# A change to a kernel

A Trainium2 kernel in raw Bass. Each change is traced through the code before it is run; then its result is given, and at the end why.

## The inputs

From the reference program:

~~~python
D_MODEL = 1024
BATCH = 1
SEQ = 512
DEPTH = 2
N_META = 16
BLOCK = 128
WINDOW = 128
RET_HEADS = 8
RET_QK_DIM = D_MODEL // 16
RET_V_DIM = D_MODEL // 8
ATT_Q_HEADS = 8
ATT_KV_HEADS = 2
ATT_GROUP = ATT_Q_HEADS // ATT_KV_HEADS
ATT_HEAD_DIM = D_MODEL // 16
ROPE_DIM = ATT_HEAD_DIM // 4
ROPE_THETA = 500000.0
XPOS_THETA = 10000.0
D_FF = 4 * D_MODEL
EPS = 1e-6
NEG_INF = -1e30
RET_QK = RET_HEADS * RET_QK_DIM
RET_V = RET_HEADS * RET_V_DIM
ATT_Q = ATT_Q_HEADS * ATT_HEAD_DIM
ATT_KV = ATT_KV_HEADS * ATT_HEAD_DIM
SPLITS = (RET_QK, RET_QK, RET_V, RET_V, ATT_Q, ATT_KV, ATT_KV, D_MODEL, D_MODEL)
D_IN = sum(SPLITS)
DEPTH_2 = 1
CHUNK = 64
MEM_LEN = 256
CONV_W = 4
GDN_HEADS = 4
GDN_DK = 128
GDN_DV = 128
GDN_QK = GDN_HEADS * GDN_DK
GDN_VD = GDN_HEADS * GDN_DV
LRU_DIM = D_MODEL // 2
LRU_BLOCKS = 8
LRU_BW = LRU_DIM // LRU_BLOCKS
LRU_C = 8.0
MIX_DIM = GDN_VD + LRU_DIM
IN_SPLITS = (3 * GDN_QK, GDN_VD, GDN_HEADS, GDN_HEADS, LRU_DIM, LRU_DIM)
XA_HEADS = 4
def setup_inputs(seed=0):
    out = dict(first_inputs(seed))
    for name, value in second_inputs(seed + 1).items():
        if name != "x":
            out[name + "_2"] = value
    return out
def setup_inputs(seed=0):
    import zlib
    import numpy as np
    out = dict(_drawn_inputs(seed))
    spreads = {}
    factors = {'attn_sink': 8.0,
     'gdn_norm_w_2': 5.519,
     'lru_conv_b_2': 5.298,
     'lru_ba_2': 8.0,
     'lru_bx_2': 8.0,
     'norm_xattn_w_2': 8.0,
     'norm_mem_w_2': 8.0,
     'norm_ffn_w_2': 10.461}
    for name, (base, spread) in spreads.items():
        noise = np.random.default_rng([zlib.crc32(name.encode()), seed]).standard_normal(out[name].shape)
        drawn = base * np.exp(spread * noise) if base else spread * noise
        out[name] = __import__('jax').numpy.asarray(drawn.astype(out[name].dtype))
    for name, factor in factors.items():
        out[name] = (out[name] * factor).astype(out[name].dtype)
    return out
~~~

## The kernel

This version passes the check below. Parts that the changes do not touch are left out, as marked.

~~~python
import concourse.bass as bass
from concourse import mybir
from contextlib import ExitStack
D, TT, NM = 1024, 528, 16
C_OFF, N = {}, 0
for _n, _w in [("ident", 128), ("ones", 128), ("onesm", 128), ("eps", 1), ("iota", 128),
               ("cosR", 528), ("sinR", 528), ("cosA", 528), ("sinA", 528), ("rel", 928),
               ("mA", 416), ("mB", 272), ("mC", 144), ("sel", 4)]:
    C_OFF[_n] = (N, _w)
    N += _w
C_W = N
C_S = 513
# ... lines 13 to 26 left out
        self.name, self.sem, self.n, self.known, self.seen = name, sem, 0, known, seen
    def tick(self, *event):
        self.n += 1
        if event:
            self.mark(*event)
        return 1
    def mark(self, *event):
        self.seen[self.name, event] = self.n
    def at(self, *event):
        return self.known.get((self.name, event), 1)
# ... lines 37 to 63 left out
def program(nc, A, out, known, seen):
    F, U32, FR = mybir.dt.float32, mybir.dt.uint32, mybir.dt.float32r
    ALU, ACT, AX = mybir.AluOpType, mybir.ActivationFunctionType, mybir.AxisListType
    MUL, ADD, SUB, MAX, MIN = ALU.mult, ALU.add, ALU.subtract, ALU.max, ALU.min
    ctx = ExitStack()
    with ctx:
        MH = ctx.enter_context(nc.sbuf_tensor("MH", [128, MHW], F))
        PSM = ctx.enter_context(nc.psum_tensor("PSM", [128, 8, 512], F))
        RAW = ctx.enter_context(nc.sbuf_tensor("RAW", [128, 3 * 1024], F))
        PARTS = ctx.enter_context(nc.sbuf_tensor("PARTS", [128, 4 * 2048], FR))
        with nc.sbuf_tensor("UF", [128, 16 * TT], F) as UF:
            pass
        UX = ctx.enter_context(nc.sbuf_tensor("UX", [128, 16 * TT], FR))
        with nc.sbuf_tensor("CN", [128, C_W - C_S], F) as CN:
# ... lines 78 to 80 left out
            with (nc.sbuf_tensor("SG", [128, 16 * TT], F) as SG,
                  nc.sbuf_tensor("GOH", [128, 8 * TT], FR) as GOH,
                  nc.sbuf_tensor("GOL", [128, 8 * TT], FR) as GOL,
                  nc.sbuf_tensor("TM", [128, 3248], F) as TM,
                  nc.sbuf_tensor("OA", [128, 8 * TT], FR) as OA):
                pass
            with (nc.sbuf_tensor("HD", [128, 16 * TT], FR) as HD,
                  nc.sbuf_tensor("FY", [128, 8 * TT], F) as FY,
                  nc.sbuf_tensor("FT", [128, 7 * TT], F) as FT):
                pass
            with (nc.sbuf_tensor("HD2", [128, 16 * TT], F),
                  nc.sbuf_tensor("XL", [128, 8 * TT], FR) as XL):
                pass
        with (nc.sbuf_tensor("AB", [128, 128], FR) as AB,
              nc.sbuf_tensor("M", [128, STAGE - 128], F) as M):
            pass
        with nc.sbuf_tensor("LOW", [128, ME_OFF], F):
            with nc.sbuf_tensor("ME", [128, 4096], FR) as ME:
                pass
        with (nc.sbuf_tensor("AC", [128, 3 * 1024], FR) as AC,
              nc.sbuf_tensor("MQ", [128, STAGE - 3072], F) as MQ):
            pass
        with nc.sbuf_tensor("CH", [128, 3 * 1024], F) as CH:
            pass
        with nc.sbuf_tensor("LOWH", [128, HO_OFF], F):
            with nc.sbuf_tensor("HO", [128, 8192], FR) as HO:
                pass
# ... lines 108 to 115 stand in the diff
        def ring(name, bufs):
            return Ring(name, bufs, (T, V, S, G), known, seen)
        con_in, cn_in, mem_in, ab_in, keys_in, out_done = (
            sem(n) for n in ("con_in", "cn_in", "mem_in", "ab_in", "keys_in", "out_done"))
        h_in = [sem(f"h_in{k}") for k in range(8)]
        con2_in = sem("con2_in")
# ... lines 122 to 129 stand in the diff
            q.mark("end", tag)
        def after_all(e, tag):
            for q in (T, V, S, G):
                e.wait_ge(q.sem, q.at("end", tag))
        at = [0]
        def place(n):
            a = at[0]
            at[0] += n
            assert at[0] <= STAGE, at[0]
            return a
# ... lines 140 to 143 left out
        T2 = 512
# ... lines 145 to 149 left out
        con = {n: MH[:, oS_ + o:oS_ + o + w] if o < C_S else CN[:, o - C_S:o - C_S + w] for n, (o, w) in C_OFF.items()}
# ... lines 151 to 157 left out
        def pv(b, n, rows=128):
# ... lines 159 to 165 left out
        def gemm(e, b, lhs, rhs, n, rows=128):
# ... lines 167 to 176 left out
        order, first = [], {}
# ... lines 178 to 197 left out
        stream("xq", [A["xattn_wq_2"][c] for c in range(8)])
        stream("xo", [A["xattn_wo_2"][c] for c in range(8)])
        stream("pq", [A["peer_wq_2"][c] for c in range(16)])
        stream("pu", [A["peer_u"][i] for i in range(128)])
        stream("pd", [A["peer_v"][i] for i in range(128)])
        class Halves:
            def __init__(self):
                self.made = {}
# ... lines 206 to 212 stand in the diff
                    for q, v in back:
                        e.wait_ge(q.sem, v)
# ... lines 215 to 232 left out
            def pool(self, e, i):
                p, r = self.parts.of(i), self.raw.of(i)
                e.wait_ge(S.sem, S.at("w", i))
                e.tensor_tensor(p[:, 1536:2048], r[:, 512:1024], p[:, 512:1024].bitcast(F), SUB).then_inc(
                    G.sem, G.tick("w", i))
                self.raw.give(G, i)
# ... lines 239 to 242 left out
        W = Halves()
        def tile_pe(e, event, i, ws, xs, n, rows=128, ready=None, last=True):
# ... lines 245 to 263 left out
        def us(lo=0, n=TT, of=(uh, ul)):
# ... lines 265 to 285 left out
        def norm_act(e, tag, tiles, n, rs, sqs, scale, ready, count=8):
# ... lines 287 to 305 left out
                part(e, b, con["ones"], sqs[k % len(sqs)], n, k, count).then_inc(T.sem, T.tick("ss", tag, k))
# ... lines 307 to 325 left out
                    e.wait_ge(G.sem, G.at("acc", self.tag, j // 7, j % 7 + 1))
# ... lines 327 to 331 left out
                        e.wait_ge(G.sem, G.at("acc", self.tag, h, k - 1))
                    a = self.buf(h, 0)
                    e.tensor_tensor(a, a, self.buf(h, k), ADD).then_inc(G.sem, G.tick("acc", self.tag, h, k))
            def total(self, e, h, b):
                e.wait_ge(G.sem, G.at("acc", self.tag, h, 7))
# ... lines 337 to 341 left out
        at[0] = 0
# ... lines 343 to 405 left out
        def in_pe(e, l):
            i0 = first["in", l]
            def tok(t):
                n, cs, _ = toks()[t]
# ... lines 410 to 443 left out
                        e.wait_ge(G.sem, G.at("acc", ("pre", l), k - 3))
# ... lines 445 to 486 left out
        def in_dve(e, l):
# ... lines 488 to 499 left out
            def sin(r):
                dst, kind, lo = rots(l)[r]
# ... lines 502 to 636 left out
        def ret_pe(e, l):
# ... lines 638 to 704 left out
            def gate(h):
# ... lines 706 to 744 left out
                        e.wait_ge(G.sem, G.at("gated", l, h - 3))
# ... lines 746 to 850 left out
                e.tensor_tensor(oS[h][:, 0:n], oS[h][:, 0:n], gx[h % 3][:, 0:n], MUL).then_inc(G.sem, G.tick("gated", l, h))
# ... lines 852 to 883 left out
        def att_pe(e, l):
# ... lines 885 to 915 left out
                m.then_inc(T.sem, T.tick("at", l, s))
            def values(s):
# ... lines 918 to 920 left out
                if n < 0 or a == 1:
                    _, back = heads_out.take("ao", l, n)
# ... lines 923 to 955 left out
                e.wait_ge(T.sem, T.at("at", l, s - 3))
# ... lines 957 to 1001 left out
                    e.wait_ge(T.sem, T.at("at", l, s - 2))
# ... lines 1003 to 1020 left out
                    e.wait_ge(T.sem, T.at("gate", l, f))
                    e.activation(fv(sg[f][:, 0:m], m), pv(ps.of("gate", l, f), m), ACT.Copy).then_inc(
                        S.sem, S.tick("gate", l, f))
# ... lines 1024 to 1040 left out
                    e.wait_ge(T.sem, T.at("at", l, s - 2))
# ... lines 1042 to 1051 left out
            tile_pe(e, ("gate", l, f), i, W.both(i), us(c0, TT - c0, ux[0]), TT - c0)
# ... lines 1053 to 1166 left out
                    e.wait_ge(G.sem, G.at("acc", ("ffpre", l), k - 3))
# ... lines 1168 to 1225 left out
                    e.wait_ge(G.sem, G.at("acc", ("ffpre", l), k - 1))
                e.tensor_tensor(tm[4][:, 0:n], tm[4][:, 0:n], sqf[(k - 1) % 3][:, 0:n], ADD).then_inc(
                    G.sem, G.tick("acc", ("ffpre", l), k))
# ... lines 1229 to 1241 left out
                e.wait_ge(T.sem, T.at("gate", l, f))
# ... lines 1243 to 1322 left out
                e.wait_ge(G.sem, G.at("acc", tag, k - 3))
# ... lines 1324 to 1328 left out
                    e.wait_ge(G.sem, G.at("acc", tag, k - 1))
                e.tensor_tensor(acc, acc, bufs[(k - 1) % 3], ADD).then_inc(G.sem, G.tick("acc", tag, k))
# ... lines 1331 to 1334 left out
            e.wait_ge(G.sem, G.at("acc", tag, 6))
            e.wait_ge(S.sem, S.at("sq", tag, 7))
            gemm(e, b, [con["ones"]] * 2, [acc, bufs[0]], n).then_inc(T.sem, T.tick("ss", tag))
# ... lines 1338 to 1378 left out
                        e.wait_ge(G.sem, G.at("acc", ("ffpre", l), 7))
                        gemm(e, b, [con["ones"]], [tm[4]], n).then_inc(T.sem, T.tick("ss", ("ffpre", l)))
# ... lines 1381 to 1399 left out
            e.wait_ge(G.sem, G.at("acc", ("ffpost", l), 6))
            e.wait_ge(S.sem, S.at("sq", ("ffpost", l), 7))
            gemm(e, b, [con["ones"]] * 2, [tm[4], sqf[0]], n).then_inc(T.sem, T.tick("ss", ("ffpost", l)))
# ... lines 1403 to 1432 left out
                    e.wait_ge(G.sem, G.at("acc", ("ffpost", l), k - 3))
# ... lines 1434 to 1450 left out
                    e.wait_ge(G.sem, G.at("acc", ("ffpost", l), k - 1))
                e.tensor_tensor(tm[4][:, 0:n], tm[4][:, 0:n], sqf[(k - 1) % 3][:, 0:n], ADD).then_inc(
                    G.sem, G.tick("acc", ("ffpost", l), k))
# ... lines 1454 to 1508 left out
        at[0] = 128
        oq, ok, ov, oz, oxr, ogt = (place(2048) for _ in range(6))
        okt, ovt, owt, ost, oT = place(2048), place(2048), place(2048), place(512), place(10 * 512)
        at[0] = STAGE - 2048 - 416 - C2_W
# ... lines 1513 to 1579 left out
                    gemm(e, b + n, [con["ones"]], [usq[(2 * p + n) % 4]], T2).then_inc(T.sem, T.tick("uss", 2 * p + n))
# ... lines 1581 to 1632 left out
                part(e, b, con["ones"], msq[k], 256, k, 8).then_inc(T.sem, T.tick("ss", "xm", k))
# ... lines 1634 to 1707 left out
            e.activation(tm2, tm2, ACT.Ln, bias=con["ones"][:, 0:1]).then_inc(S.sem, S.tick())
            e.activation(lt[:, 0:4], lt[:, 0:4], ACT.Ln, bias=con["ones"][:, 0:1]).then_inc(S.sem, S.tick("lt"))
# ... lines 1710 to 1974 left out
        def onorm_act(e, t):
# ... lines 1976 to 1980 left out
            e.activation(ors_.rearrange("p (a b) -> p a b", a=2), PSM[:, b:b + 2, :], ACT.Ln, bias=eps,
                         scale=1.0 / 128).then_inc(S.sem, S.tick())
# ... lines 1983 to 2013 left out
        def gdn_pe(e):
            def row(j):
                X, Aa, N1, E = bufs[j]
# ... lines 2017 to 2020 left out
                gemm(e, b, [con["ones"]], [E], T2).then_inc(T.sem, T.tick("row", j))
# ... lines 2022 to 2033 left out
            def first_half(j, n):
                X, Aa, N1, E = bufs[j]
# ... lines 2036 to 2052 left out
            def second_half(j, n):
                X, Aa, N1, E = bufs[j]
# ... lines 2055 to 2110 left out
                m.then_inc(T.sem, T.tick("to", j))
# ... lines 2112 to 2138 left out
        def gdn_dve(e):
            def rows(j):
                X, Aa, N1, E = bufs[j]
                for h in range(4):
                    c = 4 * j + h
                    e.tensor_scalar(hs(E, h), c2["triu"], g[:, c:c + 1], None, MUL).then_inc(V.sem, V.tick("gcol", j))
            def exponents(j):
                X, Aa, N1, E = bufs[j]
# ... lines 2147 to 2149 left out
                    V.sem, V.tick("X", j))
                e.tensor_tensor(hv(N1), c2["negU"].unsqueeze(1).to_broadcast([128, 4, 128]), row, ADD).then_inc(
                    V.sem, V.tick("N", j))
            def systems(j):
                X, Aa, N1, E = bufs[j]
# ... lines 2155 to 2159 left out
                    e.tensor_tensor(hc(Aa[:, o:o + 256])[r], kk[r, :, c], hv(X)[r, :, c], MUL).then_inc(V.sem, V.tick("A", j))
# ... lines 2161 to 2163 left out
            def level(j, n):
                X, Aa, N1, E = bufs[j]
# ... lines 2166 to 2191 left out
                            e.wait_ge(T.sem, T.at("to", j))
# ... lines 2193 to 2220 left out
        def gdn_act(e):
            def rows(j):
                e.wait_ge(V.sem, V.at("N", j))
                e.activation(bufs[j][3], PSM[:, ps.of("row", j), 0:512], ACT.Exp).then_inc(S.sem, S.tick("E", j))
                ps.give(S, "row", j)
            def prepare(j):
                X, Aa, N1, E = bufs[j]
# ... lines 2228 to 2249 left out
                e.wait_ge(T.sem, T.at("to", j))
# ... lines 2251 to 2279 left out
        def gdn_pool(e):
# ... lines 2281 to 2284 left out
            def decays(j):
                X = bufs[j][0]
# ... lines 2287 to 2293 left out
            def level(j, n):
                X, Aa, N1, E = bufs[j]
# ... lines 2296 to 2329 left out
            for j in range(4):
                X = bufs[j][0]
# ... lines 2332 to 2381 left out
                    tile_pe(e, ("xv", c, j), i + 1, xs, (wh + wh2, wl + wl2), 256, last=(j == 1))
# ... lines 2383 to 2421 left out
                    e.wait_ge(V.sem, V.at("xv", 3, 1))
# ... lines 2423 to 2452 left out
        def xa_act(e):
# ... lines 2454 to 2465 left out
            def exps(t):
                for u in (2 * t, 2 * t + 1):
# ... lines 2468 to 2471 left out
                    e.activation(s, PSM[:, ps.of("xs", t) + u % 2, 0:256], ACT.Exp, bias=y[:, 0:1],
                                 accum_out=y[:, 1:2]).then_inc(S.sem, S.tick("xexp", u))
                ps.give(S, "xs", t)
            def kept(h):
# ... lines 2476 to 2507 left out
                    e.wait_ge(G.sem, G.at("acc", "pq", o - 2))
# ... lines 2509 to 2513 left out
                e.wait_ge(T.sem, T.at("xv", c, j))
                e.tensor_copy(Vv[:, j, 256 * c:256 * c + 256], PSM[:, ps.of("xv", c, j), 0:256]).then_inc(
                    V.sem, V.tick("xv", c, j))
# ... lines 2517 to 2576 left out
        def xa_pool(e):
            for o in range(1, 8):
                e.wait_ge(S.sem, S.at("sq", "pq", o))
                if o > 1:
                    e.wait_ge(G.sem, G.at("acc", "pq", o - 1))
                e.tensor_tensor(sqP[0], sqP[0], sqP[o], ADD).then_inc(G.sem, G.tick("acc", "pq", o))
            stage_end(G, "xa")
        acts = [AC[:, i * 1024:i * 1024 + 1024] for i in range(3)]
        qb = lambda o, n: MQ[:, o:o + n]
        at[0] = 0
        oE1, oOn, oY, oGb = place(3 * 512), place(8 * 512), place(4 * 512), place(16384)
# ... lines 2588 to 2605 stand in the diff
        onA = [qb(oOn + i * 512, 512) for i in range(4)]
        onB = [qb(oOn + 2048 + i * 512, 512) for i in range(4)]
# ... lines 2608 to 2616 stand in the diff
        PAIRS = 4 * 16 + 12 * 4
        cand, eq, tif = qb(place(8 * PAIRS), 8 * PAIRS), qb(place(2048), 2048), qb(place(256), 256)
        bv, bp, pos_f = qb(place(128), 128), qb(place(128), 128).bitcast(U32), qb(place(512), 512)
        pos_i = qb(place(512), 512).bitcast(U32)
        sqF = [qb(oGb + 9216 + i * 512, 512) for i in range(8)]
        rsF = qb(oGb + 13312, 512)
        b3 = lambda ap: ap.rearrange("p (h k) -> p h k", h=8)
# ... lines 2624 to 2655 stand in the diff
            return 2 * (FILL_AT[f] - FILL_AT[0] + t8)
# ... lines 2657 to 2690 stand in the diff
                W.sp(e, iD + j)
                back(j)
        def peer_pe(e):
# ... lines 2694 to 2700 left out
                    e.wait_ge(G.sem, G.at("acc", "pq", 7))
                    gemm(e, b, [con["ones"]], [sqP[0]], T2).then_inc(T.sem, T.tick("ss", "pq"))
# ... lines 2703 to 2710 left out
            m.then_inc(T.sem, T.tick("xtm"))
            def up(i):
                tile_pe(e, ("pu", i), iU + i, W.both(iU + i), us(0, TD), TD)
# ... lines 2714 to 2726 left out
            def turn(n):
# ... lines 2728 to 2730 left out
                e.wait_ge(V.sem, V.at("chosen", n))
                for i, x in enumerate(chosen_[n]):
                    m = e.transpose(PSM[:, b, 128 * i:128 * i + 128], x, con["ident"])
                m.then_inc(T.sem, T.tick("e12", n))
            def gates(n, t8):
                b, back = ps.take("gates", n, t8)
                for q, v in back:
                    e.wait_ge(q.sem, v)
# ... lines 2739 to 2747 stand in the diff
                    m.then_inc(T.sem, T.tick("on", i4))
            for i in range(NB):
                up(i)
                if i < 4:
                    scores(ORDER[i])
                for n in turn_at(i):
                    turn(n)
                for n, t8 in gates_at(i):
                    gates(n, t8)
            acc = []
            for j in range(4):
                b, back = ps.take("pd", j)
                for q, v in back:
                    e.wait_ge(q.sem, v)
                acc += [b, b + 1]
            for i in range(NB):
# ... lines 2764 to 2769 stand in the diff
                    e.matmul(PSM[:, acc[d], 0:TD], vh[d], al, start=False, stop=False, skip_group_check=True)
# ... lines 2771 to 2779 stand in the diff
            for q, v in back:
                e.wait_ge(q.sem, v)
            for p in range(4):
# ... lines 2783 to 2786 left out
                part(e, b, con["ones"], sqF[2 * p], T2, p, 4).then_inc(T.sem, T.tick("ss", "f", p))
        def peer_act(e):
            after_all(e, "xa")
            e.dma_start(qb(oKeys, 2048), A["subkeys"]).then_inc(keys_in, 16)
            W.act(e, iP + 3)
            rstd_act(e, "pq", T2, Y[3], 1.0 / D, "ss")
            for o in range(16):
                W.act(e, iP + o + 3)
                if 2 <= o < 10:
                    e.wait_ge(V.sem, V.at("u", "pq", o - 2))
# ... lines 2797 to 2811 stand in the diff
            def evict(n, t8):
                b = ps.of("gates", n, t8)
                e.wait_ge(T.sem, T.at("on", four_at(n, t8) + 1))
                if n >= 2:
                    e.wait_ge(g_out[half_of(n)], 256 * (n // 2))
                else:
                    e.wait_ge(V.sem, max(V.at("done", ORDER[3]), V.at("dot", HERE - 1)))
# ... lines 2819 to 2824 stand in the diff
                    e.wait_ge(T.sem, T.at("pd", i - 3, 7))
                e.activation(acts[i % 3][:, 0:TD], gact[i % 4][:, 0:TD], ACT.Copy).then_inc(S.sem, S.tick("ah", i))
            for i in range(NB):
                W.act(e, iU + i + 3)
                if i == NB - 1:
                    rounded(0)
                e.wait_ge(T.sem, T.at("pu", i))
                if i >= 4:
                    e.wait_ge(a_out[i % 4], 16 * (i // 4))
                e.activation(Y[i % 4][:, 0:TD], PSM[:, ps.of("pu", i), 0:TD], ACT.Gelu_apprx_tanh).then_inc(
# ... lines 2835 to 2838 left out
                if i < 4:
                    n = ORDER[i]
                    for c in range(4):
                        e.wait_ge(T.sem, T.at("sc", n, c))
                        e.activation(scs[n][:, 512 * c:512 * c + 512], PSM[:, ps.of("sc", n, c), 0:512],
                                     ACT.Copy).then_inc(S.sem, S.tick("sc", n, c))
                        ps.give(S, "sc", n, c)
                for n in exp_at(i):
# ... lines 2847 to 2877 stand in the diff
            rstd_act(e, "f", T2, rsF, 1.0 / D, "ss", 3)
        def peer_dve(e):
# ... lines 2880 to 2925 left out
            def choice(n):
                e1, e2, gv = chosen_[n]
# ... lines 2928 to 2953 left out
                for s_, (pos, dst) in enumerate(((at2, e1), (low4, e2))):
# ... lines 2955 to 2964 left out
                    e.tensor_reduce(dst, q3, AX.X, ADD).then_inc(V.sem, V.tick("done", n))
                    yield
            def share(n):
                gv = chosen_[n][2]
                e.wait_ge(S.sem, S.at("gexp", n))
                e.tensor_reduce(sm[:, 0:8], b3(gv), AX.X, ADD).then_inc(V.sem, V.tick())
                e.wait_ge(V.sem, V.n)
                e.reciprocal(sm[:, 8:16], sm[:, 0:8]).then_inc(V.sem, V.tick())
                e.wait_ge(V.sem, V.n)
# ... lines 2974 to 3024 stand in the diff
            for i in range(NB):
                W.dve(e, iU + i + 2)
                for s_ in dots_at(i):
                    dot(s_)
# ... lines 3029 to 3032 left out
                if i == 17:
                    indices()
                for n, t8 in gates_at(i):
                    if t8 == 0:
                        e.wait_ge(S.sem, S.at("e12", FILLS[n][0]))
# ... lines 3038 to 3046 stand in the diff
                                SUB).then_inc(V.sem, V.tick("al", i))
            gated(0)
            gated(1)
            rest(0)
            for i in range(NB):
                W.dve(e, iD + i + 2)
                if i + 2 < NB:
# ... lines 3054 to 3068 stand in the diff
                if d % 2:
                    ps.give(V, "pd", d // 2)
            e.wait_ge(S.sem, S.at("sq", "f", 7))
            e.tensor_tensor(sqF[6], sqF[6], sqF[7], ADD).then_inc(V.sem, V.tick("pair", 3))
            scaled_dve(e, "f", xT, xT, lambda k: v2(32 + k), rsF, T2)
        def result(e, k):
            e.wait_ge(V.sem, V.at("scaled", "f", k))
# ... lines 3076 to 3083 stand in the diff
                o, t0 = onB[i4 % 4], FILLS[n][1] + 8 * t8 + 4
                e.wait_ge(S.sem, S.at("e12", FILLS[n][0]))
                if i4 < 4:
                    e.wait_ge(V.sem, V.at("done", ORDER[3]))
# ... lines 3088 to 3095 stand in the diff
            for i in range(NB):
                if iU + i + 3 in W.pooled:
                    for s_ in dots_at(i):
                        e.wait_ge(V.sem, V.at("dot", s_))
                    W.pool(e, iU + i + 3)
                for s_ in gathers_at(i):
                    if s_ == 0:
                        e.wait_ge(V.sem, V.at("indices"))
                    if s_ == HERE:
                        e.wait_ge(S.sem, S.at("e12", ORDER[3]))
                    if s_ >= HERE + 3:
                        e.wait_ge(V.sem, V.at("dot", s_ - 3))
                    elif 5 <= s_ < HERE:
                        e.wait_ge(V.sem, V.at("dot", s_ - 5))
# ... lines 3110 to 3122 stand in the diff
        with nc.Block() as block:
            @block.tensor
            def tensor(e):
# ... lines 3126 to 3206 left out
    for name, half, theta, rot in (("R", 32, 10000.0, 64), ("A", 8, 500000.0, 16)):
# ... lines 3208 to 3237 left out
    def put(n, a, at=0):
# ... lines 3239 to 3249 left out
def kernel(**inputs):
# ... lines 3251 to 3311 left out
    for _ in range(2):
        nc = _bacc.Bacc("TRN2", target_bir_lowering=False, num_devices=1)
        A = {n: nc.dram_tensor(n + "_dram", arrays[n + "_dram"].shape, _mybir.dt.from_np(arrays[n + "_dram"].dtype),
                               kind="ExternalInput").ap() for n in arr}
        out = nc.dram_tensor("out_dram", shape, _mybir.dt.float32, kind="ExternalOutput").ap()
        before, known = known, {}
# ... lines 3318 to 3322 left out
~~~

## The check

Each version is built for the chip and then run in the instruction-level simulator with its race detector on. The run must end, and the outputs must be finite and agree with the reference within bounds. A version can fail by a data race, a semaphore race, a deadlock, NaN or inf, wrong values, a read of memory that it has not written, or a refusal by the build. The simulator fills memory that was never written with NaN and refuses most reads of bytes that still belong to an earlier tile.

## Change 1, to the kernel above

~~~diff
--- before.py
+++ after.py
@@ -108,8 +108,8 @@
         with nc.sbuf_tensor("LOWQ", [128, XU_OFF], F):
             with nc.sbuf_tensor("XU", [128, 8192], FR) as XU:
                 pass
-        Gd = nc.dram_tensor("gates_dram", (128, 128, 416), F, kind="Internal").ap()
-        Ad = nc.dram_tensor("acts_dram", (128, 128, 416), F, kind="Internal").ap()
+        Gd = nc.dram_tensor("gates_dram", (4, 128, 128, 64), F, kind="Internal").ap()
+        Ad = nc.dram_tensor("acts_dram", (128, 128, 384), F, kind="Internal").ap()
         def sem(name):
             return ctx.enter_context(nc.semaphore(name))
         T, V, S, G = (Progress(n, sem(n), known, seen) for n in ("pe_done", "dve_done", "act_done", "pool_done"))
@@ -122,8 +122,7 @@
         ga_in = [sem(f"ga_in{i}") for i in range(4)]
         a_out = [sem(f"a_out{i}") for i in range(4)]
         g_out = [sem(f"g_out{i}") for i in range(2)]
-        g_last = [sem(f"g_last{i}") for i in range(8)]
-        few_in = sem("few_in")
+        gg_in = [sem(f"gg_in{i}") for i in range(2)]
         gu_in = [sem(f"gu_in{i}") for i in range(8)]
         gv_in = [sem(f"gv_in{i}") for i in range(8)]
         def stage_end(q, tag):
@@ -206,7 +205,7 @@
                 self.raw = ring("raw", [RAW[:, i * 1024:i * 1024 + 1024] for i in range(3)])
                 self.parts = ring("parts", [PARTS[:, i * 2048:i * 2048 + 2048] for i in range(4)])
                 self.loaded = [sem(f"w_in{i}") for i in range(3)]
-                self.pooled = {first["pu"] + i for i in range(5, 68)}
+                self.pooled = {first["pu"] + i for i in range(5, 74)} | {first["pd"] + i for i in range(4, 128)}
             def sp(self, e, k):
                 for i in range(self.made.get("sp", 0), min(k + 1, len(order))):
                     r, back = self.raw.take(i)
@@ -2588,18 +2587,13 @@
         oE2, oGt = oE1 + 512, oE1 + 1024
         chosen_ = [[CH[:, 384 * n + 128 * i:384 * n + 128 * i + 128] for i in range(3)] for n in range(4)]
         sm = qb(place(16), 16)
-        TD, FEW, HALVES = 416, 96, 64
-        xtm, few_ = qb(place(1024), 1024), qb(place(192), 192)
-        few_i = qb(place(64), 64).bitcast(U32)
-        few3 = few_.rearrange("p (i s) -> p i s", i=3)
-        spare = UF[:, 0:16 * T2].rearrange("p (k c) -> p k c", c=T2)
-        xtm4, four3 = spare[:, :, 416:480], spare[:, 0:3, 480:512]
-        few = [[few_[:, 64 * i:64 * i + 64] for i in range(3)], [spare[:, i, 480:512] for i in range(3)]]
-        few_index = [few_i, spare[:, 3, 480:512].bitcast(U32)]
+        TD, FEW, LATE = 384, 128, 20
+        xtm = qb(place(1024), 1024)
+        few_a, few_g, few_i = qb(oE1 + TD, 128), qb(oGt + TD, 128), qb(oE2 + TD, 128).bitcast(U32)
         gu = [qb(oOn, 1024), qb(oOn + 1024, 1024)] + [qb(oGb + 13312 + 1024 * i, 1024) for i in range(3)]
         gu2 = [CH[:, 1024 * i:1024 * i + 1024] for i in range(3)]
-        gv_ = [qb(oGb + 1024 * i, 1024) for i in range(8)]
-        few_y = [qb(oGb + 8192, 1024), qb(oGb + 13824, 1024)]
+        gv_ = [UF[:, 1024 * i:1024 * i + 1024] for i in range(7)]
+        few_y = UF[:, 7168:8192]
         assert at[0] <= STAGE - 3072
         E1, E2, Gt = qb(oE1, 512), qb(oE2, 512), qb(oGt, 512)
         uq = [qb(oE1 + i * 512, 512) for i in range(3)]
@@ -2608,9 +2602,11 @@
         oKeys = oOn
         tv, ti = qb(oOn + 2048, 256), qb(oOn + 2304, 256).bitcast(U32)
         gact = [qb(oOn + i * 512, 512) for i in range(4)]
-        ggate = [qb(oOn + 2048 + i * 512, 512) for i in range(4)]
+        ggate = [qb(oOn + 2048 + i * 1024, 1024) for i in range(2)]
+        gate4 = [x.rearrange("p (f n t) -> p n f t", f=4, n=4) for x in ggate]
         Y = [qb(oY + i * 512, 512) for i in range(4)]
         Gb = [MQ[:, oGb + 8192 * i:oGb + 8192 * i + 8192].rearrange("p (n t) -> p n t", t=64) for i in range(2)]
+        kept = MQ[:, oGb:oGb + 16384].rearrange("p (h n t) -> p n h t", h=2, n=128)
         scs = [qb(oGb + i * 2048, 2048) for i in range(4)]
         Qp = [qb(oGb + 8192 + i * 512, 512) for i in range(16)]
         at[0] = oGb + 8192
@@ -2624,32 +2620,42 @@
         iota = con["iota"]
         NB = 128
         iP, iU, iD = first["pq"], first["pu"], first["pd"]
-        ORDER = [3, 0, 1, 2]
-        HERE = 46
-        FILLS = [(3, 384, 4)] + [(g // 2, 64 * g, 8) for g in range(6)]
-        FILL_AT = [70] + [74 + 8 * g for g in range(6)]
+        ORDER, END = [3, 0, 1, 2], [15, 34, 53, 72]
+        HERE, THERE = 30, FEW - LATE
+        FILLS = [(g // 2, 64 * g, 8) for g in range(6)]
+        FILL_AT = [74 + 8 * g for g in range(6)]
         def pieces_by(i):
-            return 38 * i / 14 if i < 14 else 38 + 114 * (i - 14) / 54
+            c = sum(i >= x for x in END)
+            if c == 4:
+                return 38 * 4
+            lo = END[c - 1] if c else 1
+            return 38 * c + 38 * (i - lo) / (END[c] - lo)
         def exp_at(i):
-            return [n for c, n in enumerate(ORDER) if i == 18 * c + 15]
+            return [n for n, x in zip(ORDER, END) if i == x + 1]
         def share_at(i):
-            return [n for c, n in enumerate(ORDER) if i == 18 * c + 16]
+            return [n for n, x in zip(ORDER, END) if i == x + 2]
         def turn_at(i):
-            return [n for c, n in enumerate(ORDER) if i == 18 * c + 18]
+            return [n for n, x in zip(ORDER, END) if i == x + 4 and n < 3]
         def dots_at(i):
-            return [s_ for s_ in range(FEW) if i == dot_at(s_)]
+            return [s_ for s_ in range(THERE) if i == dot_at(s_)]
         def dot_at(s_):
-            return 21 + 45 * s_ // (HERE - 1) if s_ < HERE else 77 + 49 * (s_ - HERE) // (FEW - 1 - HERE)
+            return 21 + 50 * s_ // (HERE - 1) if s_ < HERE else 80 + 46 * (s_ - HERE) // (THERE - 1 - HERE)
         def rows(s_):
-            return (gu[s_ % 5], gu_in[s_ % 5], s_ // 5 + 1) if s_ < HERE else (
-                gu2[s_ % 3], gu_in[5 + s_ % 3], (s_ - HERE) // 3 + 1)
+            if s_ < HERE:
+                return gu[s_ % 5], gu_in[s_ % 5], s_ // 5 + 1
+            return gu2[s_ % 3], gu_in[5 + s_ % 3], (s_ - HERE) // 3 + 1
+        def late(r):
+            return gv_[r % 7], gv_in[r % 7], r // 7 + 1
         def gathers_at(i):
-            return [s_ for s_ in range(FEW) if i == (
-                (18 if s_ < 5 else dot_at(s_ - 5) + 1) if s_ < HERE else (75 if s_ < HERE + 3 else dot_at(s_ - 3) + 1))]
-        def sums_at(i):
-            return [s_ for s_ in range(FEW) if i == 6 + 114 * s_ // 95]
-        def group(s_):
-            return (0, s_) if s_ < HALVES else (1, s_ - HALVES)
+            return [s_ for s_ in range(THERE) if i == (
+                (18 if s_ < 5 else dot_at(s_ - 5) + 1) if s_ < HERE else (77 if s_ < HERE + 3 else dot_at(s_ - 3) + 1))]
+        def late_by(r):
+            return 6 + 116 * r // (FEW + LATE - 1)
+        WHOLE = late_by(LATE)
+        def late_at(i):
+            return [r for r in range(FEW + LATE) if i == late_by(r)]
+        def late_gathers_at(i):
+            return [r for r in range(FEW + LATE) if i == (0 if r < 7 else late_by(r - 7) + 1)]
         def gates_at(i):
             return [(f, i - FILL_AT[f]) for f, (_, _, eights) in enumerate(FILLS) if 0 <= i - FILL_AT[f] < eights]
         def four_at(f, t8):
@@ -2657,34 +2663,34 @@
         def last_at(f):
             return FILL_AT[f] + FILLS[f][2] - 1
         def out_sp(i):
-            return [(f, c) for f in range(7) for c in range(8) if i == last_at(f) + 5 + 3 * c // 4]
+            return [(f, c) for f in range(4) for c in range(8) if i == last_at(f) + 5 + 3 * c // 4]
         def out_act(i):
-            return [(f, c) for f in range(7) for c in range(8, 16) if i == last_at(f) + 1 + 3 * (c - 8) // 4]
+            return [(f, c) for f in range(4) for c in range(8, 16) if i == last_at(f) + 1 + 3 * (c - 8) // 4]
         def half_of(f):
-            return (f + 1) % 2
+            return f % 2
         def gates_out(f, c):
-            lo, m = FILLS[f][1], 8 * FILLS[f][2]
-            return (Gd[8 * c:8 * c + 8, :, lo:lo + m].rearrange("n p t -> p n t"), Gb[half_of(f)][:, 8 * c:8 * c + 8, 0:m])
+            return Gd[f, :, 8 * c:8 * c + 8, :], Gb[half_of(f)][:, 8 * c:8 * c + 8, :]
         def peer_sp(e):
             def back(j):
                 if j in (0, 112):
                     for s_ in a_out:
                         e.wait_ge(s_, 16 * (28 if j == 0 else 32))
                 if j == 0:
-                    e.wait_ge(g_out[0], 16 * 48)
-                if j % 8 == 0 and j < 64:
-                    e.wait_ge(g_last[j // 8], 16)
-                elif j == 64:
-                    e.wait_ge(g_out[1], 16 * 56)
+                    for out_ in g_out:
+                        e.wait_ge(out_, 16 * 32)
                 if j >= 4:
                     e.wait_ge(V.sem, V.at("al", j - 4))
                 e.dma_start(gact[j % 4][:, 0:TD], Ad[j]).then_inc(ga_in[j % 4], 16)
-                e.dma_start(ggate[j % 4][:, 0:TD], Gd[j]).then_inc(ga_in[j % 4], 16)
+                if j % 4 == 0:
+                    if j >= 8:
+                        e.wait_ge(V.sem, V.at("gated", j - 5))
+                    e.dma_start(ggate[j // 4 % 2].rearrange("p (f m) -> p f m", f=4),
+                                Gd[:, :, j:j + 4, :].rearrange("f p n t -> p f (n t)")).then_inc(gg_in[j // 4 % 2], 16)
             for i in range(NB + 4):
                 W.sp(e, iU + i)
                 for f, c in out_sp(i):
                     e.wait_ge(S.sem, S.at("gates", f, FILLS[f][2] - 1))
-                    e.dma_start(*gates_out(f, c)).then_inc(g_last[c] if f == 6 else g_out[half_of(f)], 16)
+                    e.dma_start(*gates_out(f, c)).then_inc(g_out[half_of(f)], 16)
                 if i >= NB:
                     back(i - NB)
             for j in range(4, NB):
@@ -2739,9 +2745,11 @@
                 for half in range(2):
                     i4 = four_at(n, t8) + half
                     a, o = onA[i4 % 4], onB[i4 % 4]
-                    e.wait_ge(V.sem, V.at("onA", i4))
                     if half:
+                        e.wait_ge(S.sem, S.at("onA", i4))
                         e.wait_ge(G.sem, G.at("onB", i4))
+                    else:
+                        e.wait_ge(V.sem, V.at("onA", i4))
                     for i in range(4):
                         m = e.matmul(PSM[:, b + half, 128 * i:128 * i + 128], a[:, 128 * i:128 * i + 128],
                                      o[:, 128 * i:128 * i + 128], start=True, stop=True, skip_group_check=True)
@@ -2764,6 +2772,8 @@
                 vh, vl = W.both(iD + i)
                 ah, al = acts[i % 3][:, 0:TD], acts[i % 3][:, 512:512 + TD]
                 e.wait_ge(V.sem, V.at("w", iD + i))
+                if iD + i in W.pooled:
+                    e.wait_ge(G.sem, G.at("w", iD + i))
                 e.wait_ge(V.sem, V.at("al", i))
                 for d in range(8):
                     e.matmul(PSM[:, acc[d], 0:TD], vh[d], ah, start=(i == 0), stop=False, skip_group_check=True)
@@ -2771,9 +2781,8 @@
                     m = e.matmul(PSM[:, acc[d], 0:TD], vl[d], ah, start=False, stop=(i == NB - 1), skip_group_check=True)
                     if i == NB - 1:
                         e.wait_ge(V.sem, V.at("sum", FEW - 1))
-                        for w, lo, hi in ((0, 448, 512), (1, 416, 448)):
-                            m = e.matmul(PSM[:, acc[d], lo:hi], few_y[w][:, 128 * d:128 * d + 128], few[w][1], start=True,
-                                         stop=True, skip_group_check=True)
+                        m = e.matmul(PSM[:, acc[d], TD:T2], few_y[:, 128 * d:128 * d + 128], con["ident"], start=True,
+                                     stop=True, skip_group_check=True)
                     m.then_inc(T.sem, T.tick("pd", i, d))
                 W.parts.give(T, iD + i)
             b, back = ps.take("ss", "f")
@@ -2797,15 +2806,8 @@
                     e.activation(uh[o - 2][:, 0:T2], uq[(o - 2) % 3], ACT.Copy).then_inc(S.sem, S.tick("uh", "pq", o - 2))
             e.wait_ge(T.sem, T.at("xtm"))
             b = ps.of("xtm")
-            e.activation(xtm[64:128].rearrange("p (a b) -> p a b", a=2), PSM[64:128, b:b + 2, :], ACT.Copy).then_inc(
-                S.sem, S.tick())
-            e.activation(xtm4[32:64], PSM[32:64, b:b + 2, :].rearrange("p a (k c) -> p (a k) c", c=64),
-                         ACT.Copy).then_inc(S.sem, S.tick("xtm"))
+            e.activation(xtm.rearrange("p (a b) -> p a b", a=2), PSM[:, b:b + 2, :], ACT.Copy).then_inc(S.sem, S.tick("xtm"))
             ps.give(S, "xtm")
-            e.wait_ge(S.sem, S.n)
-            e.dma_start(xtm[0:64], xtm[64:128]).then_inc(few_in, 16)
-            for w in (0, 2, 3):
-                e.dma_start(xtm4[32 * w:32 * w + 32], xtm4[32:64]).then_inc(few_in, 16)
             def store(i):
                 e.wait_ge(S.sem, S.at("gelu", i))
                 e.dma_start(Ad[i], Y[i % 4][:, 0:TD]).then_inc(a_out[i % 4], 16)
@@ -2819,6 +2821,18 @@
                 e.activation(Gb[half_of(n)][:, :, 8 * t8:8 * t8 + 8], PSM[:, b:b + 2, :].rearrange("p a (t n) -> p n (a t)", n=128),
                              ACT.Copy).then_inc(S.sem, S.tick("gates", n, t8))
                 ps.give(S, "gates", n, t8)
+            def one_hots(n, t8):
+                i4 = four_at(n, t8) + 1
+                a, t0 = onA[i4 % 4], FILLS[n][1] + 8 * t8 + 4
+                if i4 < 4:
+                    e.wait_ge(V.sem, V.at("done", ORDER[3]))
+                else:
+                    e.wait_ge(T.sem, T.at("on", i4 - 4))
+                for i in range(4):
+                    e.activation(a[:, 128 * i:128 * i + 128], iota, ACT.Abs, bias=E1[:, t0 + i:t0 + i + 1],
+                                 scale=-1.0).then_inc(S.sem, S.tick("off", i4))
+                e.wait_ge(S.sem, S.at("off", i4))
+                e.activation(a, a, ACT.Relu, bias=con["ones"][:, 0:1], scale=-1.0).then_inc(S.sem, S.tick("onA", i4))
             def rounded(i):
                 e.wait_ge(V.sem, V.at("gated", i))
                 if i >= 3:
@@ -2847,31 +2861,27 @@
                     e.wait_ge(V.sem, V.at("done", n))
                     e.activation(chosen_[n][2], chosen_[n][2], ACT.Exp).then_inc(S.sem, S.tick("gexp", n))
                     e.preload_act_table(ACT.Gelu_apprx_tanh)
-                if i == 17:
-                    e.wait_ge(V.sem, V.at("chosen", 3))
-                    three = CH[:, 1152:1536].rearrange("p (i s) -> p i s", i=3)
-                    e.dma_start(few3[0:64], three[64:128, :, 0:64]).then_inc(few_in, 16)
-                    for w in (0, 2, 3):
-                        e.dma_start(four3[32 * w:32 * w + 32], three[32:64, :, 32 * w:32 * w + 32]).then_inc(few_in, 16)
                 for n in turn_at(i):
                     e.wait_ge(T.sem, T.at("e12", n))
                     dst = MQ[:, oE1:oE1 + 1536].rearrange("p (i t) -> p i t", i=3)[:, :, 128 * n:128 * n + 128]
                     e.activation(dst, PSM[:, ps.of("e12", n), 0:384].rearrange("p (i t) -> p i t", i=3),
                                  ACT.Copy).then_inc(S.sem, S.tick("e12", n))
                     ps.give(S, "e12", n)
+                for n, t8 in gates_at(i + 1):
+                    one_hots(n, t8)
                 for n, t8 in gates_at(i):
                     evict(n, t8)
                 for f, c in out_act(i):
                     e.wait_ge(S.sem, S.at("gates", f, FILLS[f][2] - 1))
                     e.dma_start(*gates_out(f, c)).then_inc(g_out[half_of(f)], 16)
             store(NB - 1)
-            e.wait_ge(V.sem, V.at("dot", FEW - 1))
-            for a, _, _ in few:
-                e.activation(a, a, ACT.Gelu_apprx_tanh).then_inc(S.sem, S.tick("few"))
             for i in range(NB):
                 W.act(e, iD + i + 2)
                 if i + 1 < NB:
                     rounded(i + 1)
+                if i == WHOLE - 1:
+                    e.wait_ge(V.sem, V.at("dot", FEW - 1))
+                    e.activation(few_a, few_a, ACT.Gelu_apprx_tanh).then_inc(S.sem, S.tick("few"))
             for d in range(8):
                 e.wait_ge(V.sem, V.at("acc", d))
                 e.activation(sqF[d], xT[d], ACT.Square).then_inc(S.sem, S.tick("sq", "f", d))
@@ -2974,51 +2984,40 @@
                 e.tensor_tensor(b3(gv), b3(gv), sm[:, 8:16].unsqueeze(2).to_broadcast([128, 8, 16]), MUL).then_inc(
                     V.sem, V.tick("chosen", n))
             def one_hots(n, t8):
-                for half in range(2):
-                    i4 = four_at(n, t8) + half
-                    a, o, t0 = onA[i4 % 4], onB[i4 % 4], FILLS[n][1] + 8 * t8 + 4 * half
-                    if i4 >= 4:
-                        e.wait_ge(T.sem, T.at("on", i4 - 4))
-                    for i in range(4):
-                        e.tensor_scalar(a[:, 128 * i:128 * i + 128], iota, E1[:, t0 + i:t0 + i + 1], Gt[:, t0 + i:t0 + i + 1],
-                                        ALU.is_equal, MUL).then_inc(V.sem, V.tick("onA", i4))
-                    if i4 % 2 == 0:
-                        e.tensor_tensor(o.rearrange("p (t n) -> p t n", t=4), iota.unsqueeze(1).to_broadcast([128, 4, 128]),
-                                        E2[:, t0:t0 + 4].unsqueeze(2).to_broadcast([128, 4, 128]), ALU.is_equal).then_inc(
-                                            V.sem, V.tick("onA", i4))
+                i4 = four_at(n, t8)
+                a, o, t0 = onA[i4 % 4], onB[i4 % 4], FILLS[n][1] + 8 * t8
+                if i4 >= 4:
+                    e.wait_ge(T.sem, T.at("on", i4 - 4))
+                for i in range(4):
+                    e.tensor_scalar(a[:, 128 * i:128 * i + 128], iota, E1[:, t0 + i:t0 + i + 1], Gt[:, t0 + i:t0 + i + 1],
+                                    ALU.is_equal, MUL).then_inc(V.sem, V.tick("onA", i4))
+                e.tensor_tensor(o.rearrange("p (t n) -> p t n", t=4), iota.unsqueeze(1).to_broadcast([128, 4, 128]),
+                                E2[:, t0:t0 + 4].unsqueeze(2).to_broadcast([128, 4, 128]), ALU.is_equal).then_inc(
+                                    V.sem, V.tick("onA", i4))
             def indices():
+                e1, e2, gv = chosen_[3]
                 e.wait_ge(V.sem, V.at("chosen", 3))
-                three = CH[:, 1152:1536].rearrange("p (i s) -> p i s", i=3)
-                e.tensor_copy(few3[64:128], three[64:128, :, 64:128]).then_inc(V.sem, V.tick())
-                e.tensor_copy(four3[32:64], three[32:64, :, 32:64]).then_inc(V.sem, V.tick())
-                e.wait_ge(few_in, 16 * 8)
+                e.tensor_copy(few_g, gv).then_inc(V.sem, V.tick("few_g"))
+                e.scalar_tensor_tensor(out=e2, in0=e2, scalar=128.0, in1=e1, op0=MUL, op1=ADD).then_inc(V.sem, V.tick())
                 e.wait_ge(V.sem, V.n)
-                for a, x, _ in few:
-                    e.scalar_tensor_tensor(out=x, in0=x, scalar=128.0, in1=a, op0=MUL, op1=ADD).then_inc(V.sem, V.tick())
-                e.wait_ge(V.sem, V.n)
-                for w in range(2):
-                    e.tensor_copy(few_index[w], few[w][1]).then_inc(V.sem, V.tick("indices"))
+                e.tensor_copy(few_i, e2).then_inc(V.sem, V.tick("indices"))
             def dot(s_):
-                x, landed, turn_ = rows(s_)
-                w, c = group(s_)
+                x, landed, turn_ = rows(s_) if s_ < THERE else late(s_ - THERE)
                 e.wait_ge(landed, 16 * turn_)
-                xv = x.rearrange("p (k c) -> p k c", c=64) if w else x
-                e.scalar_tensor_tensor(out=xv, in0=xv, scalar=1.0, in1=xtm4 if w else xtm, op0=MUL, op1=MUL,
-                                       accum_out=few[w][0][:, c:c + 1]).then_inc(V.sem, V.tick("dot", s_))
+                if s_ == 0:
+                    e.wait_ge(S.sem, S.at("xtm"))
+                e.scalar_tensor_tensor(out=x, in0=x, scalar=1.0, in1=xtm, op0=MUL, op1=MUL,
+                                       accum_out=few_a[:, s_:s_ + 1]).then_inc(V.sem, V.tick("dot", s_))
             def sum_(s_):
-                w, c = group(s_)
-                x, a, y = gv_[s_ % 8], few[w][0][:, c:c + 1], few_y[w]
-                e.wait_ge(gv_in[s_ % 8], 16 * (s_ // 8 + 1))
+                x, landed, turn_ = late(LATE + s_)
+                a = few_a[:, s_:s_ + 1]
+                e.wait_ge(landed, 16 * turn_)
                 if s_ == 0:
-                    e.wait_ge(g_out[1], 16 * 56)
-                    for done in g_last:
-                        e.wait_ge(done, 16)
-                if c == 0:
                     e.wait_ge(V.sem, V.at("few"))
-                    e.tensor_scalar(y, x, a, None, MUL).then_inc(V.sem, V.tick("sum", s_))
+                    e.tensor_scalar(few_y, x, a, None, MUL).then_inc(V.sem, V.tick("sum", s_))
                 else:
                     e.wait_ge(V.sem, V.at("sum", s_ - 1))
-                    e.scalar_tensor_tensor(out=y, in0=x, scalar=a, in1=y, op0=MUL, op1=ADD).then_inc(
+                    e.scalar_tensor_tensor(out=few_y, in0=x, scalar=a, in1=few_y, op0=MUL, op1=ADD).then_inc(
                         V.sem, V.tick("sum", s_))
             pieces = (n for n in ORDER for _ in choice(n))
             made = 0
@@ -3038,9 +3037,13 @@
                         e.wait_ge(V.sem, V.at("done", ORDER[3]))
                     one_hots(n, t8)
             def gated(i):
-                e.wait_ge(ga_in[i % 4], 32 * (i // 4 + 1))
-                x = gact[i % 4][:, 0:TD]
-                e.tensor_tensor(x, x, ggate[i % 4][:, 0:TD], MUL).then_inc(V.sem, V.tick("gated", i))
+                e.wait_ge(ga_in[i % 4], 16 * (i // 4 + 1))
+                x, y = (gact[i % 4][:, 256 * h:256 * h + 256 - 128 * h].rearrange("p (f t) -> p f t", t=64) for h in range(2))
+                if i == 0:
+                    e.wait_ge(S.sem, S.at("gates", 5, 7))
+                e.tensor_tensor(y, y, kept[:, i], MUL).then_inc(V.sem, V.tick())
+                e.wait_ge(gg_in[i // 4 % 2], 16 * (i // 8 + 1))
+                e.tensor_tensor(x, x, gate4[i // 4 % 2][:, i % 4], MUL).then_inc(V.sem, V.tick("gated", i))
             def rest(i):
                 e.wait_ge(S.sem, S.at("ah", i))
                 e.tensor_tensor(acts[i % 3][:, 512:512 + TD], gact[i % 4][:, 0:TD], acts[i % 3][:, 0:TD].bitcast(F),
@@ -3054,15 +3057,14 @@
                     gated(i + 2)
                 if i + 1 < NB:
                     rest(i + 1)
-                if i == 2:
-                    e.tensor_tensor(few[0][1], con["ident"][:, 0:64], con["ident"][:, 64:128], ADD).then_inc(V.sem, V.tick())
-                    e.tensor_reduce(few[1][1], con["ident"].rearrange("p (q c) -> p c q", q=4), AX.X, ADD).then_inc(
-                        V.sem, V.tick())
+                if i == WHOLE:
                     e.wait_ge(S.sem, S.at("few"))
-                    for a, _, gate in few:
-                        e.tensor_tensor(a, a, gate, MUL).then_inc(V.sem, V.tick("few"))
-                for s_ in sums_at(i):
-                    sum_(s_)
+                    e.tensor_tensor(few_a, few_a, few_g, MUL).then_inc(V.sem, V.tick("few"))
+                for r in late_at(i):
+                    if r < LATE:
+                        dot(THERE + r)
+                    else:
+                        sum_(r - LATE)
             for d in range(8):
                 e.wait_ge(T.sem, T.at("pd", NB - 1, d))
                 e.tensor_tensor(xT[d], PSM[:, ps.of("pd", d // 2) + d % 2, 0:T2], xT[d], ADD).then_inc(V.sem, V.tick("acc", d))
@@ -3076,8 +3078,7 @@
             e.dma_start(out[128 * k:128 * k + 128, :], xT[k]).then_inc(out_done, 16)
         def peer_pool(e):
             def gather(to, table, s_, landed):
-                w, c = group(s_)
-                e.indirect_dma_start(to, None, table, bass.IndirectOffsetOnAxis(ap=few_index[w][:, c:c + 1], axis=0)).then_inc(
+                e.indirect_dma_start(to, None, table, bass.IndirectOffsetOnAxis(ap=few_i[:, s_:s_ + 1], axis=0)).then_inc(
                     landed, 16)
             def one_hots(n, t8):
                 i4 = four_at(n, t8) + 1
@@ -3088,8 +3089,8 @@
                 else:
                     e.wait_ge(T.sem, T.at("on", i4 - 4))
                 for i in range(4):
-                    e.tensor_scalar(o[:, 128 * i:128 * i + 128], iota, E2[:, t0 + i:t0 + i + 1], None,
-                                    ALU.is_equal).then_inc(G.sem, G.tick("onB", i4))
+                    e.tensor_scalar(o[:, 128 * i:128 * i + 128], iota, E2[:, t0 + i:t0 + i + 1], Gt[:, t0 + i:t0 + i + 1],
+                                    ALU.is_equal, MUL).then_inc(G.sem, G.tick("onB", i4))
             for i in range(3):
                 if iU + i in W.pooled:
                     W.pool(e, iU + i)
@@ -3110,13 +3111,21 @@
                     gather(rows(s_)[0], A["peer_rows"], s_, rows(s_)[1])
                 for n, t8 in gates_at(i):
                     one_hots(n, t8)
-            e.wait_ge(g_out[0], 16 * 48)
-            for s_ in range(FEW):
-                if s_ >= 8:
-                    e.wait_ge(V.sem, V.at("sum", s_ - 8))
-                else:
-                    e.wait_ge(V.sem, V.at("al", s_ + 1))
-                gather(gv_[s_ % 8], A["peer_v"].rearrange("n p d -> (n p) d"), s_, gv_in[s_ % 8])
+            for i in range(NB):
+                if iD + i + 2 in W.pooled:
+                    W.pool(e, iD + i + 2)
+                for r in late_gathers_at(i):
+                    if r == 0:
+                        e.wait_ge(T.sem, T.at("pu", NB - 1))
+                    if r >= LATE + 7:
+                        e.wait_ge(V.sem, V.at("sum", r - LATE - 7))
+                    elif r >= 7:
+                        e.wait_ge(V.sem, V.at("dot", THERE + r - 7))
+                    to, landed, _ = late(r)
+                    if r < LATE:
+                        gather(to, A["peer_rows"], THERE + r, landed)
+                    else:
+                        gather(to, A["peer_v"].rearrange("n p d -> (n p) d"), r - LATE, landed)
             for p in range(3):
                 e.wait_ge(S.sem, S.at("sq", "f", 2 * p + 1))
                 e.tensor_tensor(sqF[2 * p], sqF[2 * p], sqF[2 * p + 1], ADD).then_inc(G.sem, G.tick("pair", p))
~~~

### Trace

1. Hunks in order.
   - Gd becomes (4,128,128,64) and Ad 384 wide. `g_last` and `few_in` go, and `gg_in` comes.
   - `pooled` grows to pu 5..73 and pd 4..127.
   - Few-token buffers: `few_a/few_g/few_i` sit in columns 384:512 of E1/Gt/E2. `gv_` and `few_y` sit in UF. `ggate` is 2x1024, `kept` views both Gb halves, and TD=384.
   - The schedule changes: END, HERE=30, THERE=108, LATE=20, six fills.
   - SP stores fills 0..3 and loads gates four rows at a time.
   - PE waits S/G for odd one-hots, G `w` in pd, and issues one final identity matmul.
   - ACT makes odd `onA`. DVE makes even ones, dots, sums and a split `gated`. Pool weights odd `onB` and interleaves late gathers.

2. Gate layout. `Gd[f, :, 8c:8c+8, :]` takes [128,8,64] from Gb. The load "f p n t -> p f (n t)" fills 4x256 = 1024 columns, and gate4's [p,n,f,t] at i%4 gives [128,4,64]. x is gact[0:256] as [128,4,64]. y is gact[256:384] as [128,2,64], against `kept[:, i]` of [128,2,64]. Fill 4 is in half 0 and fill 5 in half 1, so h=0,1 are tokens 256..319 and 320..383. The shapes and token order agree.

3. g_out counts. Each stored fill makes 16 DMAs, 256 counts. Half 0 gets fills 0 and 2, half 1 gets 1 and 3, total 512 each; `back(0)` waits 16*32 = 512. evict n=2 and 3 wait 256; n=4 and 5 wait 512. Fill 2's stores start only after evict 2 has seen 256, so neither count mixes fills.

4. Can evict 2 (ACT i=90) hang on fill 0's last SP store? last_at(0)=81, and c=7 goes out at SP i=81+5+5=91. `W.sp(iU+91)` needs raw of iU+88, consumed by DVE at i=86 and by ACT at i=85. Fill 5 at i=114 needs SP i=115, hence raw 112, also earlier. ACT's stores end at last_at+6. No cycle.

5. One-hots. First trip: ACT at i=73 makes i4=1 for gates at 74, waiting `V.at("done", ORDER[3])`. END[3]=72, so pieces reach 152 at DVE i=72; dot 29 is at 21+50=71. That done tick lies after the last use of gu[0] and gu[1], which share bytes with onA. The next trip (i4=3) waits the same; from ACT i=75 on, trips wait T "on" i4-4, whose PE work is at the previous i. The values |E1-iota| then relu(1-that) give exactly 1 or 0 on integers, with the wait on "off" between. Pool multiplies Gt into onB, so even and odd products both carry the gate once. PE half 1 waits S onA and G onB.

6. Does ACT read E1 that ACT itself wrote, unordered? e12 n=0 is at i=38 and read at 73; n=2 is at 76 and first read at 105. `store` waits on `S.at("gelu", i)` for later i, a completion value past those writes. Closed.

7. Gb reuse. Half 0 overlaps scs; half 1 overlaps choice scratch and gu[2..4]. evict for n<2 waits max(done of n=2, dot 29), which covers all of them. Scratch from oGb+8192 that is printed adds to 896+2048+256+256+512+512 = 4480, below 13312-8192 = 5120.

8. Indices. Share for n=3 is at i=17, the same trip as `indices()`. The share call must lie in unprinted lines 3029-3032, before `if i == 17`, since no printed line calls it. turn_at skips n=3, so no e12 copy overwrites E1/E2/Gt columns 384:512.

9. Direct gathers. s=30 uses gu2[0], turn 1; reuse waits dot s-3. s=33: Pool i=81 waits dot 30 (DVE i=80), and DVE consumes it at i=81. Pool's extra wait on dots happens only for i+3<=73, so not here. The last, s=107, is gathered at 125 and consumed at 126. dot 0 waits S "xtm". The transposes feeding partitions 0:32 are unprinted; the old 32:64 and 64:128 use for tokens 416.. and 448.. fits a 384 origin.

10. Late ring. late_by(r)=6+116r//147: r=19 at 20, r=20 at 21=WHOLE, r=147 at 122. Slot r%7 has turn r//7+1. Reuse waits dot 108+r-7 for r=7..26 (r=26 waits dot 127) and sum r-27 from r=27. r=147 is gathered at trip 117. Each landing wait has one DMA in flight per semaphore.

11. Does ACT's wait for dot 127 at i=20 lock with DVE? DVE i=20 needs ah 21, given by `rounded(21)`, which stands before that wait on ACT; gather r=19 was issued at Pool trip 16. DVE then waits "few" at i=21. No cycle.

12. UF overwrite: uh/ul are read by pu matmuls. Gather r=0 waits `T.at("pu", NB - 1)`; few_y is first written after a late landing, hence after the same wait. Ordered.

13. Does ggate land on onB while PE still reads fills 4 and 5? The g_out waits cover only fills 0..3. Before `back(0)`, SP executes `W.sp(iU+128)`, which reuses raw of iU+125. That split is done by ACT at i=122, after evict(5,7) at 121 waited the last "on". The raw return (take body partly unprinted, its back waits shown) therefore follows PE's last onB read. gact over onA closes alike.

14. `kept` readers: gated(0) waits `S.at("gates", 5, 7)`, the last eviction. sqF writes over half 1 follow `V.at("acc", d)`, after gated 127. gated's two writes are disjoint, and the marked tick is the second.

15. gg_in: loads at j=0,4,8..; slot 0's second waits gated(3), the last row of group 0. DVE needs 16*(i//8+1). ga_in drops to one DMA per row and 16*(i//4+1). Agreement.

16. Pooled pd: Pool trips 2..125 make iD+4..127, and earlier loops reach only iD+2, not pooled. PE waits G "w". SP needing raw iD+4 for iD+7 comes later than Pool trip 2.

17. Last matmul: few_y.T @ ident into 384:512, start=True. By the Trainium skill on PSUM, first_mm clears bits of the bank, not data; columns 0:384 already had their last accumulation in that bank. It waits sum 127 (DVE i=122). 512 fp32 fits one bank.

18. Nothing found fails. The riskiest new access is the ggate load over onB, closed by the raw ring behind `W.sp`; the gather over UF is closed by the pu wait. Residual doubt lies in unprinted split and ring bodies. Forecast: the version passes.

Verdict before the run: it passes the check (chance of passing: 80 in 100).

### Result

The version passed the check. It also gave the right result on a Trainium2 chip.

## Why change 1 passed

A near version deadlocked:

~~~text
DeadlockException: Deadlock detected!
simulate(): machine quiescent with 33 timeline(s) still parked — deadlock:
  core 0 I-17963: parked on SemWait { wait: SyncWait { sync_type: semaphore, id: 103, ant_name: Some("pool_done"), wait_mode: sem_ge_imm, wait_value: Some(402), wait_reg: None }, receive_overhead_ns: 29 }
  core 0 I-27964: parked on SemWait { wait: SyncWait { sync_type: semaphore, id: 102, ant_name: Some("act_done"), wait_mode: sem_ge_imm, wait_value: Some(1617), wait_reg: None }, receive_overhead_ns: 7 }
[cut]
~~~

From that version to this one:

~~~diff
--- before.py
+++ after.py
@@ -2640,5 +2640,5 @@
             return [s_ for s_ in range(THERE) if i == dot_at(s_)]
         def dot_at(s_):
-            return 21 + 50 * s_ // (HERE - 1) if s_ < HERE else 77 + 49 * (s_ - HERE) // (THERE - 1 - HERE)
+            return 21 + 50 * s_ // (HERE - 1) if s_ < HERE else 80 + 46 * (s_ - HERE) // (THERE - 1 - HERE)
         def rows(s_):
             if s_ < HERE:
@@ -2649,5 +2649,5 @@
         def gathers_at(i):
             return [s_ for s_ in range(THERE) if i == (
-                (18 if s_ < 5 else dot_at(s_ - 5) + 1) if s_ < HERE else (75 if s_ < HERE + 3 else dot_at(s_ - 3) + 1))]
+                (18 if s_ < 5 else dot_at(s_ - 5) + 1) if s_ < HERE else (77 if s_ < HERE + 3 else dot_at(s_ - 3) + 1))]
         def late_by(r):
             return 6 + 116 * r // (FEW + LATE - 1)
~~~

The tightest place is Pool's gather of `s_ == HERE` (30), which waits `S.at("e12", ORDER[3])`. ORDER[3] is 2 and its END is 72, so PE's `turn(2)` and ACT's copy fall at trip 76.

Pool issues the gathers of a trip before that trip's `one_hots`. PE's `gates(0,1)` at trip 75 needs `G.at("onB", 3)`, which Pool makes at trip 75.

In the near version gather 30 stood at 75. Pool at 75 waited for ACT's e12 of trip 76. ACT's e12 needed PE's `turn(2)` of trip 76 (by the code ACT already stops in `evict(0, 1)` of trip 75, on PE's `on` 3), and PE stood at trip 75 waiting for onB 3, which sat behind the gather. That closes a cycle of three engines.

The message fits. The wait on `pool_done` 402 is likely PE's onB wait, and the one on `act_done` 1617 is likely DVE's, in `W.dve(e, iU + i + 2)` at trip 77, for the split that ACT makes at trip 76; the message names neither engine.

Here `77 if s_ < HERE + 3` puts gather 30 after Pool's `one_hots` of 75 and 76. PE then passes `gates(0,1)` and reaches `turn(2)`, so ACT can finish e12. The dots moved from 77 to 80 with it. That old dots at 77 would pass with the new gathers is not run.

The deciding rule is in-order issue per engine queue together with the code's waits; the parked waits in the message agree.

The trace in hindsight. The forecast was right. Step 8 comes nearest to the deciding line: "gather 30 (Pool i=77) waits e12 of n=2 (ACT i=76)". It uses that order only to protect CH and does not follow PE's `onB` wait back to Pool, the cycle that the near version met; step 9 counts the later gathers without testing it either.

The result settles the doubt of step 18 about the unprinted split and ring bodies for this run. Step 8's share call, step 6's `store` calls and step 13's raw return rested on left-out lines.

To carry over. When a gather that waits on another engine's result is moved to an earlier trip, check what the issuing engine still has queued behind it in that trip, and whether the engine producing the awaited result needs that work first.
